# A change to a kernel

A Trainium2 kernel in raw Bass. Each change is traced through the code before it is run; then its result is given, and at the end why.

## The inputs

From the reference program:

~~~python
D_MODEL = 1024
BATCH = 1
SEQ = 1024
DEPTH = 2
DEC_BATCH = 8
DEC_SEQ = 8
PAST_LEN = 4096
PAGE_SIZE = 128
F32 = jnp.float32
EPS = 1e-6
N_EVEN = (DEPTH + 1) // 2
N_ODD = DEPTH // 2
GLA_HEADS = 4
GLA_DK = 64
GLA_DV = 128
GLA_RANK = 16
GLA_TAU = 16.0
GLA_CHUNK = 64
GLA_QK = GLA_HEADS * GLA_DK
GLA_VW = GLA_HEADS * GLA_DV
MLA_HEADS = 8
MLA_NOPE = 64
MLA_ROPE = 32
MLA_V = 64
MLA_QK = MLA_NOPE + MLA_ROPE
MLA_VW = MLA_HEADS * MLA_V
Q_LORA = 384
KV_LORA = 256
ROPE_THETA = 10000.0
Q_BLOCK = 128
EVEN_SPLITS = (GLA_QK, GLA_QK, GLA_VW, GLA_VW, GLA_RANK, Q_LORA, KV_LORA, MLA_ROPE, MLA_VW)
EVEN_IN = sum(EVEN_SPLITS)
EVEN_MIX = GLA_VW + MLA_VW
D_RNN = 1280
RNN_BLOCKS = 10
RNN_BW = D_RNN // RNN_BLOCKS
CONV_W = 4
LRU_C = 8.0
kernel_name = 'hybrid_gla_mla_rglru_step'
~~~

The reference program's inputs, by name, type and shape:

~~~text
x_prompt: float32 [1, 1024, 1024]
x_sample: float32 [8, 8, 1024]
state_gla: float32 [1, 8, 4, 64, 128]
cache_ckv: float32 [1, 320, 128, 256]
cache_kr: float32 [1, 320, 128, 32]
state_rglru_h: float32 [1, 8, 1280]
state_rglru_conv: float32 [1, 8, 3, 1280]
page_table: int32 [8, 32]
ln_even: float32 [1, 1024]
w_in_even: float32 [1, 1024, 2736]
gla_w_f2: float32 [1, 16, 256]
gla_b_f: float32 [1, 256]
gla_out_norm: float32 [1, 128]
mla_q_norm: float32 [1, 384]
mla_kv_norm: float32 [1, 256]
mla_w_uq: float32 [1, 384, 768]
mla_w_ukv: float32 [1, 256, 1024]
mla_qh_norm: float32 [1, 96]
mla_kh_norm: float32 [1, 96]
w_out_even: float32 [1, 1024, 1024]
ln_odd: float32 [1, 1024]
w_in_odd: float32 [1, 1024, 2560]
conv_w: float32 [1, 4, 1280]
conv_b: float32 [1, 1280]
rg_w_a: float32 [1, 10, 128, 128]
rg_b_a: float32 [1, 1280]
rg_w_x: float32 [1, 10, 128, 128]
rg_b_x: float32 [1, 1280]
rg_lambda: float32 [1, 1280]
w_out_odd: float32 [1, 1280, 1024]
~~~

## The kernel

This version passes the check below. Parts that the changes do not touch are left out, as marked.

~~~python
from contextlib import ExitStack
import itertools
import numpy as np
import concourse.bass as bass
from concourse import mybir
F32 = mybir.dt.float32
F32R = mybir.dt.float32r
I32 = mybir.dt.int32
ALU = mybir.AluOpType
ACT = mybir.ActivationFunctionType
X = mybir.AxisListType.X
EPS = 1e-6
# ... lines 13 to 19 left out
PT = SEQ // P
TILES = PT + 1
# ... lines 22 to 28 left out
QW = HG * DK
# ... lines 30 to 48 left out
def rows(t):
    return P if t < PT else NS
# ... lines 51 to 68 left out
        self.dve_steps = Steps(self.sem("dve_steps"))
# ... lines 70 to 137 left out
def split_high(act, high, whole):
    return act.activation(high, whole, ACT.Copy)
def split_low(dve, low, whole, high):
    return dve.tensor_tensor(low, whole, high.bitcast(F32), ALU.subtract)
def norm_project_even(c, d, src, constants_of, xh, xl, gla_in, qm, km, et):
# ... lines 143 to 151 left out
    with ExitStack() as ctx:
# ... lines 153 to 191 left out
        before = {u: n for n, (u, _, _) in enumerate(spilled)}
# ... lines 193 to 203 left out
        with nc.Block() as block:
# ... lines 205 to 388 left out
            def _(act):
# ... lines 390 to 397 left out
                def norm(t):
# ... lines 399 to 401 left out
                    act.activation(xn[t % 2][0:rows(t), :], xs[t % NX][0:rows(t), :], ACT.Copy,
# ... lines 403 to 416 left out
                def keep_v(t):
# ... lines 418 to 422 left out
                    act.activation(v[:, t, :], pz[t % 2][:, 0, :], ACT.Copy).then_inc(kept, 1)
# ... lines 424 to 460 left out
                for u, (b, i) in enumerate(units):
# ... lines 462 to 473 left out
                    elif b == Q:
# ... lines 475 to 477 left out
                        act.activation(dst[:, 0:2 * third].rearrange("p (a n) -> p a n", a=2), z[:, 0:2, 0:third],
                                       ACT.Copy, scale=scale)
                        act.activation(dst[:, 2 * third:], z[:, 2, 0:TOK - 2 * third], ACT.Copy, scale=scale)\
# ... lines 481 to 491 left out
                    else:
# ... lines 493 to 501 left out
                        if i < PT:
                            act.activation(dst, z[:, 0, 0:w], ACT.Silu if b == GA else ACT.Copy).then_inc(kept, 1)
# ... lines 504 to 510 left out
                        if (b, i) == (GA, 0):
                            act.wait_ge(fa_turned, TILES)
                            step(act, act.activation(fa[:, 0:SEQ], fat[0], ACT.Copy))
                            act.activation(fa[:, SEQ:], fat[1], ACT.Copy).then_inc(fa_kept, 1)
# ... lines 515 to 522 left out
def gla(c, d, big, ga, v, qk, qm, km, et, cqk, lat, wuq):
    first_sem = len(c.own)
    nc = c.nc
    with ExitStack() as ctx:
# ... lines 527 to 531 left out
        k_tok = c.sb(ctx, "k_tok", [P, 2, QW])
        S = c.sb(ctx, "S", [P, 4, 2, DV])
# ... lines 534 to 540 left out
        pa, pk = [z[:, 0:2, :] for z in pak], pak[0][:, 2:4, :].rearrange("p a n -> p (a n)")
# ... lines 542 to 544 left out
        a_kept, inter_made = c.sem("a_kept"), c.sem("gla_inter_made")
        k_made, k_kept = c.sem("k_made"), c.sem("k_kept")
        u_made, s_made = c.sem("u_made"), c.sem("s_made")
# ... lines 548 to 550 left out
        state_out = c.shared("gla_state_out")
        wq_in = c.shared("mla_wq_in")
        q_zeroed, ga_scaled = c.sem("q_zeroed"), c.sem("ga_scaled")
        tile_in = [c.sem(f"gla_tile_in{i}") for i in range(3)]
        o_summed, o_rooted = c.sem("o_summed"), c.sem("o_rooted")
        latents_squared = c.sem("latents_squared")
        NC = NCH + NB
        def out_of(t):
            return pos[:, t % 2, :, 0:2 * DV].rearrange("p a (i n) -> p a i n", i=2)
        def turned_of(t):
            return pos[:, t % 2, 0, :].rearrange("p (h n) -> p h n", h=HG)
        def heads_of(ap):
            return ap.rearrange("p (i a) n -> p a i n", a=2)
        with nc.Block() as block:
            @block.sync
            def _(sp):
                for dst, name in ((cm, "gla_causal"), (cms, "gla_causal_s"), (rm, "gla_rows")):
                    sp.dma_start(dst[:, :], d[name]).then_inc(masks_in, 16)
                for t in range(TILES):
                    r = rows(t)
                    sp.dma_start(ga[0:r, t, :], d["ga"][cols(t), :]).then_inc(tile_in[t // 3], 16)
                    sp.dma_start(cqk[0:r, t, :], d["cqk"][cols(t), :]).then_inc(tile_in[t // 3], 16)
                sp.dma_start(S0[:, :, :, :], d["state_gla"]).then_inc(gla_in, 16)
                for part in tile_in:
                    sp.wait_ge(part, 96)
                sp.dma_start(wuq[:, :, :], d["mla_w_uq"].rearrange("(k p) n -> p k n", p=P)).then_inc(wq_in, 16)
                sp.dma_start(d["kr_p"].rearrange("(t p) n -> p t n", p=P), cqk[:, 0:PT, QL + KVL:]).then_inc(state_out, 16)
                sp.dma_start(d["kr_s"], cqk[0:NS, PT, QL + KVL:]).then_inc(state_out, 16)
                sp.wait_ge(s_made, 2 * NC)
                sp.dma_start(d["gla_state"][:, 0], S[:, NCH % 4, :, :]).then_inc(state_out, 16)
                sp.dma_start(d["gla_state"][:, 1:], S0[:, :, :, :]).then_inc(state_out, 16)
            @block.tensor
            def _(pe):
                def scores(t):
                    if t >= 1:
                        pe.wait_ge(k_kept, t)
                    for h in range(HG):
                        w = HALVES[h % 2]
                        mm = pe.matmul(pa[h % 2][0:rows(t), h // 2, 0:rows(t)], km[w, h // 2, cols(t)],
                                       qm[w, h // 2, cols(t)], start=True, stop=True)
                    for i in range(2):
                        mm = pe.transpose(pk[0:rows(t), i * P:(i + 1) * P], qk[:, 2 + i, cols(t)],
                                          c.ident[:, :])
                    mm.then_inc(k_made, 1)
                def updates(t):
                    pe.wait_ge(k_kept, t + 1)
                    for par in range(2):
                        n = 2 * t + par
                        if n >= 2:
                            pe.wait_ge(s_made, 2 * (n - 1))
                        s = slice(par * CH, par * CH + CH)
                        for h in range(HG):
                            w = HALVES[h % 2]
                            mm = pe.matmul(pu[n % 2][w, h // 2, :], k_tok[s, t % 2, h * DK:(h + 1) * DK],
                                           v[s, t, h * DV:(h + 1) * DV], start=True, stop=True)
                        mm.then_inc(u_made, 1)
                def turn(t):
                    pe.wait_ge(o_done, t + 1)
                    for h in range(HG):
                        mm = pe.transpose(turned_of(t)[:, h, 0:rows(t)], o[0:rows(t), t % 2, h * DV:(h + 1) * DV],
                                          c.ident[0:rows(t), 0:rows(t)])
                    mm.then_inc(x_made, 1)
                scores(0)
                updates(0)
                for t in range(PT):
                    scores(t + 1)
                    po = out_of(t)
                    pe.wait_ge(a_kept, t + 1)
                    if t >= 2:
                        pe.wait_ge(x_kept, t - 1)
                    for h in range(HG):
                        pe.matmul(po[:, h % 2, h // 2, :], a_sb[:, t % 2, h, :], v[:, t, h * DV:(h + 1) * DV],
                                  start=(h < 2), stop=True, skip_group_check=True)
                    pe.wait_ge(s_made, 2 * (2 * t + 1))
                    for par in range(2):
                        n = 2 * t + par
                        if n:
                            for i in range(2):
                                for a, w in enumerate(HALVES):
                                    mm = pe.matmul(po[HALVES[par], a, i, :],
# ... lines 631 to 640 stand in the diff
                pe.wait_ge(x_kept, PT - 1)
                pe.wait_ge(gla_in, 16)
                for i in range(2):
                    for b in range(NB):
                        for a, w in enumerate(HALVES):
                            mm = pe.matmul(po[0:NS, a, i, :], qz[w, i, b, :], S0[w, b, i, :],
                                           start=(i == 0 and b == 0), stop=True, skip_group_check=True)
                mm.then_inc(inter_made, 1)
                pe.wait_ge(inter_made, 1)
                for h in range(HG):
                    mm = pe.matmul(po[0:NS, h % 2, h // 2, :], a_sb[0:NS, PT % 2, h, 0:NS], v[0:NS, PT, h * DV:(h + 1) * DV],
                                   start=False, stop=True, skip_group_check=True)
                mm.then_inc(o_made, 1)
                turn(PT - 1)
                pe.wait_ge(zk_made, 1)
                for b in range(NB):
                    n = NCH + b
                    pe.wait_ge(s_made, 2 * (n - 1))
                    for h in range(HG):
                        w = HALVES[h % 2]
                        mm = pe.matmul(pu[n % 2][w, h // 2, :], kz[:, b, h * DK:(h + 1) * DK],
                                       v[0:NS, PT, h * DV:(h + 1) * DV], start=True, stop=True)
                    mm.then_inc(u_made, 1)
                turn(PT)
            @block.gpsimd
            def _(pool):
                pool.memset(qz[:, :, :, :], 0.0).then_inc(q_zeroed, 1)
                def gates(t):
                    g4 = ga[0:rows(t), t, :].rearrange("p (h n) -> p h n", h=HG)
                    pool.wait_ge(tile_in[t // 3], 96)
                    pool.tensor_tensor(g4, g4, over(c.out_norm[0:rows(t), :], 1, HG), ALU.mult).then_inc(ga_scaled, 1)
                gates(0)
                gates(1)
                for t in range(TILES):
                    if t + 2 < TILES:
                        gates(t + 2)
                    r = r4[0:rows(t), t, :]
                    pool.wait_ge(o_summed, t + 1)
                    c.pool_steps(pool, pool.tensor_scalar(r, r, EPS, None, ALU.add))
                    c.inverse_root(pool, r).then_inc(o_rooted, 1)
                pool.wait_ge(latents_squared, 1)
                c.pool_steps(pool, pool.tensor_scalar(lat[:, 0:PT, 0:2], lat[:, 0:PT, 0:2], EPS, None, ALU.add))
                c.pool_steps(pool, pool.tensor_scalar(lat[0:NS, PT:, 0:2], lat[0:NS, PT:, 0:2], EPS, None, ALU.add))
                for m in (lat[:, 0:PT, 0:2], lat[0:NS, PT:, 0:2]):
                    c.pool_steps(pool, pool.tensor_tensor(m, m, over(c.mhalf[0:m.shape[0], :], 1, m.shape[1])
# ... lines 686 to 693 stand in the diff
                        c.act_steps(act, act.activation(csq[0:r, 0:b - a], cqk[0:r, t, a:b], ACT.Square,
                                                        scale=n ** -0.5, accum_out=lat[0:r, t, i:i + 1]))
                    if t == PT:
                        act.sem_inc(latents_squared, 1)
                    act.wait_ge(o_made, t + 1)
                    if t >= 1:
                        act.wait_ge(o_summed, t)
                    act.activation(sq[0:r, :].rearrange("p (a n) -> p a n", a=2),
                                   pos[0:r, t % 2, :, 0:2 * DV], ACT.Square,
                                   scale=DV ** -0.5).then_inc(o_squared, 1)
                    if t >= 1:
                        act.wait_ge(x_made, t)
                        act.activation(big[:, 0:4, cols(t - 1)], turned_of(t - 1), ACT.Copy).then_inc(x_kept, 1)
                act.wait_ge(x_made, TILES)
                act.activation(big[:, 0:4, cols(PT)], turned_of(PT)[:, :, 0:NS], ACT.Copy).then_inc(x_kept, 1)
            @block.vector
            def _(dve):
                step = c.dve_steps
                dve.wait_ge(masks_in, 48)
                def keep(t):
                    r = rows(t)
                    dve.wait_ge(k_made, t + 1)
                    if t >= 2:
                        dve.wait_ge(o_made, t - 1)
                    mask = cm if t < PT else cms
                    step(dve, dve.scalar_tensor_tensor(out=a_sb[0:r, t % 2, 0:HG:2, 0:r], in0=pa[0][0:r, :, 0:r],
                                                       scalar=3e38, in1=over(mask[0:r, :], 1, 2),
                                                       op0=ALU.min, op1=ALU.mult))
# ... lines 722 to 730 stand in the diff
                        dve.wait_ge(s_made, 2 * n)
                    if NCH > n >= 4:
                        dve.wait_ge(o_made, (n - 4 + 1) // 2 + 1)
                    for i in range(2):
                        if n == 0:
                            dve.tensor_copy(S[:, 1, i, :], pu[0][:, i, :]).then_inc(s_made, 1)
                            continue
                        old = S[:, n % 4, i, :] if n < NCH else S0[:, n - NCH, i, :]
                        new = S[:, (n + 1) % 4, i, :] if n < NCH else old
                        dve.scalar_tensor_tensor(out=new, in0=old, scalar=et[:, i, n:n + 1],
                                                 in1=pu[n % 2][:, i, :], op0=ALU.mult, op1=ALU.add)\
                           .then_inc(s_made, 1)
                def sums(t):
                    r = rows(t)
                    dve.wait_ge(o_squared, t + 1)
                    dve.tensor_reduce(r4[0:r, t, :], sq[0:r, :].rearrange("p (h n) -> p h n", h=HG), X, ALU.add)\
                       .then_inc(o_summed, 1)
                def finish(t):
                    r = rows(t)
                    dve.wait_ge(o_rooted, t + 1)
                    dve.wait_ge(ga_scaled, t + 1)
                    if t >= 2:
                        dve.wait_ge(x_made, t - 1)
                    ov = heads_of(o[0:r, t % 2, :].rearrange("p (h n) -> p h n", h=HG))
                    step(dve, dve.tensor_tensor(ov, out_of(t)[0:r],
                                                over(r4[0:r, t, :].rearrange("p (a i) -> p a i", a=2), 3, DV), ALU.mult))
                    dve.tensor_tensor(o[0:r, t % 2, :], o[0:r, t % 2, :], ga[0:r, t, :], ALU.mult).then_inc(o_done, 1)
                keep(0)
                state(0)
                state(1)
                for t in range(PT):
                    keep(t + 1)
                    if t >= 1:
                        finish(t - 1)
                    sums(t)
                    if t == 0:
                        dve.wait_ge(q_zeroed, 1)
                        for b in range(NB):
                            last = dve.tensor_copy(qz[:, :, b, b * NT:(b + 1) * NT],
                                                   qk[:, 0:2, SEQ + b * NT:SEQ + (b + 1) * NT])
                        last.then_inc(z_made, 1)
                    if t + 1 < PT:
                        state(2 * t + 2)
                        state(2 * t + 3)
                dve.wait_ge(gla_in, 16)
                dve.wait_ge(k_kept, TILES)
                for b in range(NB):
                    last = dve.tensor_scalar(kz[:, b, :], k_tok[0:NS, PT % 2, :], rm[:, b:b + 1], None, ALU.mult)
                last.then_inc(zk_made, 1)
                finish(PT - 1)
                sums(PT)
                dve.wait_ge(o_made, TILES)
                for b in range(NB):
                    state(NCH + b)
                finish(PT)
    c.retire(first_sem)
def rotate(dve, step, out, x, a, b, rot, each=False):
    n, h = x.shape[1], ROPE // 2
    def r(lo, hi):
        return rot[:, :, lo:hi] if each else over(rot[:, lo:hi], 1, n)
    step(dve, dve.tensor_tensor(a, x, r(0, ROPE), ALU.mult))
    step(dve, dve.tensor_tensor(b[:, :, 0:h], x[:, :, h:], r(ROPE, ROPE + h), ALU.mult))
    step(dve, dve.tensor_tensor(b[:, :, h:], x[:, :, 0:h], r(ROPE + h, 2 * ROPE), ALU.mult))
    return dve.tensor_tensor(out, a, b, ALU.add)
def mla_heads(c, d, cqk, lat, QT, QS, KT, VB, wuq):
    first_sem = len(c.own)
    nc = c.nc
    with ExitStack() as ctx:
        wukv = c.sb(ctx, "wukv", [P, 2, HM * (NOPE + VD)])
        cT = c.sb(ctx, "cT", [P, 2, 5, P])
        q = c.sb(ctx, "q", [P, 2, HM, QKD])
        k = c.sb(ctx, "k", [P, 2, HM, QKD])
        sqq = c.sb(ctx, "sqq", [P, HM, QKD])
        sqk = c.sb(ctx, "sqk", [P, HM, NOPE])
        rqk = c.sb(ctx, "rqk", [P, 2, 2, HM])
        krr = c.sb(ctx, "krr", [P, TILES, ROPE])
        ta = c.sb(ctx, "ta", [P, HM, ROPE])
        tb = c.sb(ctx, "tb", [P, HM, ROPE])
        pt = c.ps(ctx, "mla_pt", [P, HM, P])
        pq = c.ps(ctx, "mla_pq", [P, 2, 512])
# ... lines 811 to 824 left out
        with nc.Block() as block:
# ... lines 826 to 893 left out
            def _(act):
                act.wait_ge(state_out, 64)
                def latents(t):
# ... lines 897 to 899 left out
                    act.activation(cT[:, t % 2, :, 0:rows(t)], pt[:, 0:5, 0:rows(t)], ACT.Copy).then_inc(ct_kept, 1)
                def heads(t):
                    act.wait_ge(q_turned, t + 1)
                    act.activation(QT[:, :, cols(t)] if t < PT else QS[:, :, :], ph[0:QKD, :, 0:rows(t)], ACT.Copy)\
                       .then_inc(QT_kept, 1)
                    if t < PT:
                        act.wait_ge(k_turned, t + 1)
                        act.activation(KT[:, :, cols(t)], pt[0:QKD, :, 0:rows(t)], ACT.Copy).then_inc(KT_kept, 1)
                latents(0)
                for t in range(TILES):
# ... lines 910 to 917 left out
                    act.activation(four(q[0:r, t % 2]), pq4, ACT.Copy)
# ... lines 919 to 921 left out
                    if t < PT:
                        act.activation(VB[0:r, t, :].rearrange("p (a h w) -> p a h w", a=2, w=VD),
                                       kv4(r)[:, :, :, NOPE:], ACT.Copy)
                    act.activation(four(sqk[0:r, :, :]), kv4(r)[:, :, :, 0:NOPE], ACT.Square, scale=QKD ** -0.5)
                    act.activation(four(k[0:r, t % 2, :, 0:NOPE]), kv4(r)[:, :, :, 0:NOPE], ACT.Copy).then_inc(kv_kept, 1)
# ... lines 927 to 977 left out
def prompt_attention(c, d, big, QT, KT, VB, gbT, wk, nmask):
# ... lines 979 to 1005 left out
    with ExitStack() as ctx:
# ... lines 1007 to 1034 left out
        with nc.Block() as block:
# ... lines 1036 to 1104 left out
            def _(act):
                for n, (i, h) in enumerate(units):
# ... lines 1107 to 1117 left out
                    for at in parts[n]:
                        if at % 2 == 0:
                            _, lo, hi = order[at]
                            act.wait_ge(turned, at + 1)
                            act.activation(prT[:, n % 4, lo:hi, :], pt[at % 2][:, 0:hi - lo, :], ACT.Copy).then_inc(kept_act, 1)
# ... lines 1123 to 1171 left out
def page_queries(c, d, QS, wk, nmask, WQ, qhl, QR, M, ACC, table, rotp, cp, kr, pages_in):
    first_sem = len(c.own)
    nc = c.nc
    with ExitStack() as ctx:
# ... lines 1176 to 1193 left out
        with nc.Block() as block:
# ... lines 1195 to 1252 left out
            def _(act):
                step = c.act_steps
                act.wait_ge(pe_done, 1)
                act.activation(wkT[:, :, :], p4[0:NOPE, :, :], ACT.Copy).then_inc(act_done, 1)
                act.wait_ge(pe_done, 3)
                step(act, act.activation(ckT[:, :, :], pc[:, 0:2, :], ACT.Copy))
                act.activation(krT[:, :], pc[0:ROPE, 2, :], ACT.Copy).then_inc(act_done, 1)
                act.wait_ge(parts_made, 1)
                act.activation(WQ[:, 1].rearrange("p k s a n -> p (k s a) n")[:, :, 0:HM // 2 * NOPE],
                               WQ[:, 0].rearrange("p k s a n -> p (k s a) n")[:, :, 0:HM // 2 * NOPE], ACT.Copy)
# ... lines 1263 to 1316 left out
def paged(c, d, WQ, qhl, QR, M, ACC, table, rotp, cp, kr, pages_in, w_first):
# ... lines 1318 to 1336 left out
    with ExitStack() as ctx:
# ... lines 1338 to 1358 left out
        pk = [c.ps(ctx, f"pg_k{i}", [P, 2, 512]) for i in range(2)]
# ... lines 1360 to 1372 left out
        def spread_in(b):
            return po[:, P:P + HQ] if b < NB - 1 else pk[0][:, 0, 0:HQ]
        def ended(p):
            return [(b, p - NPG * (b + 1)) for b in range(NB) if 0 <= p - NPG * (b + 1) < LAST]
        with nc.Block() as block:
# ... lines 1378 to 1421 left out
            def _(pe):
# ... lines 1423 to 1442 left out
                def expand(p):
# ... lines 1444 to 1449 left out
                    for a in range(2):
                        for m, (w, s) in enumerate(((ch, 0), (ch, 1), (cl, 0))):
                            for k in range(2):
                                mm = pe.matmul(pk[p % 2][:, a, 0:WIDE + HQ // 2], w[:, p % CS, k, :], WQ[:, b % 2, k, s, a, :],
# ... lines 1454 to 1502 left out
            def _(act):
                def keep_keys(g):
                    act.wait_ge(kr_turned, g + 1)
                    if g >= 2:
                        act.wait_ge(roped, g - 1)
                    act.activation(krT[:, g % 2, :], turned_keys, ACT.Copy).then_inc(krT_kept, 1)
                def high(p):
# ... lines 1510 to 1512 left out
                    act.activation(ch[:, p % CS, :, :], pc[p % 2][:, :, :], ACT.Copy).then_inc(high_kept, 1)
                def squares(p):
# ... lines 1515 to 1518 left out
                    act.activation(sq[:, p % 2, :, :].rearrange("p (a h) w -> p a (h w)", a=2), pk[p % 2][:, :, 0:WIDE],
# ... lines 1520 to 1522 left out
                    act.activation(s1[:, b % 2, l, :].rearrange("p (a n) -> p a n", a=2), pk[p % 2][:, :, WIDE:WIDE + HQ // 2],
                                   ACT.Copy).then_inc(scores_kept, 1)
                def after(b, l):
# ... lines 1526 to 1532 left out
                    if l == AT["keep"]:
# ... lines 1534 to 1536 left out
                        act.activation(av[:, :], po[:, 0:KVL + 1], ACT.Copy).then_inc(values_kept, 1)
                high(0)
                high(1)
                for p in range(NPAGES + LAST):
                    if p + 2 < NPAGES:
                        if p == 2:
                            keep_keys(0)
                        if p % GP == 2:
                            keep_keys(p // GP + 1)
# ... lines 1546 to 1681 left out
def finish_even(c, d, big, wk, ACC, w, w_first, residual, result, gain, first):
# ... lines 1683 to 1686 left out
    with ExitStack() as ctx:
# ... lines 1688 to 1702 left out
        py = [c.ps(ctx, f"out0_py{i}", [P, 2, 512]) for i in range(2)]
# ... lines 1704 to 1716 left out
        with nc.Block() as block:
# ... lines 1718 to 1811 left out
            def _(act):
# ... lines 1813 to 1824 left out
                for t in range(TILES):
# ... lines 1826 to 1835 left out
                    act.activation(xn[0:r, :], y[0:r, t % 2, :], ACT.Copy, scale=ri[0:r, t:t + 1]).then_inc(normed, 1)
# ... lines 1837 to 1892 left out
def rglru_and_out(c, d, xh, xl, x, yT, first, w8, w, residual, result):
    nc = c.nc
    HIST = CW - 1
    with ExitStack() as ctx:
# ... lines 1897 to 1924 left out
        u_made, g_made, gate_made, gates = c.sem("u_made_o"), c.sem("g_made"), c.sem("gate_made"), c.sem("gates")
# ... lines 1926 to 1955 left out
        with nc.Block() as block:
# ... lines 1957 to 2032 left out
            def _(pe):
                with pe.Fori(0, RB // 2) as i:
                    for s in range(2):
                        n = 2 * i + s
                        for z, kept, made in ((0, u_kept, u_made), (1, g_kept, g_made)):
# ... lines 2038 to 2094 left out
            def _(act):
# ... lines 2096 to 2105 left out
                def block_of(i, s, then=False):
                    n = 2 * i + s
                    act.wait_ge(u_made, n + 1)
                    act.wait_ge(y_made, n + 2)
                    act.activation(us[:, :, HIST:], pz[0][:, 2, last:last + NS].rearrange("p (b q) -> p b q", b=NB), ACT.Copy)\
                       .then_inc(prep, 1)
                    act.activation(two_thirds(up[:, HIST:]), pz[0][:, 0:2, 0:third], ACT.Copy)
                    act.activation(up[:, HIST + 2 * third:], pz[0][:, 2, 0:last], ACT.Copy).then_inc(u_kept, 1)
# ... lines 2114 to 2285 left out
        both = outer.enter_context(ExitStack())
# ... lines 2287 to 2431 left out
~~~

## The check

Each version is built for the chip and then run in the instruction-level simulator with its race detector on. The run must end, and the outputs must be finite and agree with the reference within bounds. A version can fail by a data race, a semaphore race, a deadlock, NaN or inf, wrong values, a read of memory that it has not written, or a refusal by the build. The simulator fills memory that was never written with NaN and refuses most reads of bytes that still belong to an earlier tile.

## Change 1, to the kernel above

~~~diff
--- before.py
+++ after.py
@@ -631,10 +631,10 @@
                                                    qk[w, i, t * P + par * CH:t * P + par * CH + CH],
                                                    S[w, n % 4, i, :], start=False, stop=True, skip_group_check=True)
                     mm.then_inc(o_made, 1)
+                    if t + 1 < PT:
+                        updates(t + 1)
                     if t >= 1:
                         turn(t - 1)
-                    if t + 1 < PT:
-                        updates(t + 1)
                 pe.wait_ge(a_kept, PT + 1)
                 pe.wait_ge(z_made, 1)
                 po = out_of(PT)
@@ -686,8 +686,17 @@
                                                           .broadcast_to(list(m.shape)), ALU.pow))
             @block.scalar
             def _(act):
+                def keep_keys(t):
+                    act.wait_ge(k_made, t + 1)
+                    if t >= 2:
+                        act.wait_ge(u_made, 2 * (t - 1))
+                    act.wait_ge(a_kept, t + 1)
+                    act.activation(k_tok[0:rows(t), t % 2, :], pk[0:rows(t), :], ACT.Copy).then_inc(k_kept, 1)
+                keep_keys(0)
                 for t in range(TILES):
                     r = rows(t)
+                    if t + 1 < TILES:
+                        keep_keys(t + 1)
                     act.wait_ge(tile_in[t // 3], 96)
                     for i, (a, b) in enumerate(((0, QL), (QL, QL + KVL), (QL + KVL, QL + KVROW))):
                         n = (QL, KVL, QKD)[i]
@@ -722,9 +731,6 @@
                     dve.scalar_tensor_tensor(out=a_sb[0:r, t % 2, 1:HG:2, 0:r], in0=pa[1][0:r, :, 0:r], scalar=3e38,
                                              in1=over(mask[0:r, :], 1, 2), op0=ALU.min, op1=ALU.mult)\
                        .then_inc(a_kept, 1)
-                    if t >= 2:
-                        dve.wait_ge(u_made, 2 * (t - 1))
-                    dve.tensor_copy(k_tok[0:r, t % 2, :], pk[0:r, :]).then_inc(k_kept, 1)
                 def state(n):
                     dve.wait_ge(u_made, n + 1)
                     if n:
~~~

### Trace

1. Hunks in order.
 - PE loop: `updates(t + 1)` moves ahead of `turn(t - 1)`. Touched: k_tok, v, pu, o, pos, with k_kept, s_made, u_made, o_done, x_made.
 - ACT: a new `keep_keys(t)` waits on k_made, u_made and a_kept, copies pk to k_tok, and increments k_kept. It runs at 0 before the loop and at t+1 in each trip below TILES.
 - DVE `keep`: the u_made wait and the pk copy go.

2. Operands: ACT reads PSUM and writes SBUF, both legal. The output `k_tok[0:rows(t), t % 2, :]` is 2*128 = 256 columns wide, as is `pk`, flattened from `pak[0][:, 2:4, :]`. The pak and pu allocations are left out. The shape, slot and partition range equal those of the removed copy. Every k_kept increment now comes from ACT, in its strict FIFO.

3. Do ACT and DVE meet in the bank of `pak[0]`? pa[0] and pk share that tensor. In keep(t), DVE reads pa[0] under `step(...)`, then pa[1] with `.then_inc(a_kept, 1)`. ACT waits `a_kept, t + 1` before reading pk, so both DVE reads have completed. The next DVE read, keep(t+1), waits k_made t+2; that comes from scores(t+1), which itself waits `k_kept, t+1`. ACT's read is therefore complete by then.

4. Could PE overwrite pa while DVE still reads it? scores(t) waits only `k_kept, t`, formerly an increment by DVE itself. Now ACT's increment for tile t-1 follows its wait on a_kept = t, so the chain DVE → ACT → PE covers pa[0], pa[1] and pk. This wait matters, because FIFO order on DVE no longer supplies the link.

5. k_tok reuse: keep_keys(2) waits u_made 2, the end of updates(0), the last reader of slot 0. keep_keys(5) waits 8, the end of updates(3), slot 1. keep_keys(8) waits 14, the end of updates(6), slot 0. On the read side, updates(t) waits `k_kept, t + 1`. DVE's kz loop crosses engines now and has `dve.wait_ge(k_kept, TILES)`, which is 9, the copy of tile 8.

6. Does another DVE access depend on the removed u_made wait? state(n) waits `u_made, n + 1` before reading pu. The a_sb overwrite has `o_made, t - 1`. S reuse has its own o_made wait. None loses an order.

7. First trips, for a cycle. scores(0) gives k_made 1; keep(0) gives a_kept 1; keep_keys(0) gives k_kept 1; updates(0) gives u_made 2. PE trip 0 issues scores(1), k_made 2. DVE finishes state(0) and state(1), s_made 4, then keep(1), a_kept 2. ACT keep_keys(1) gives k_kept 2. PE reaches o_made 1, and updates(1) needs k_kept 2 and s_made 2, then 4: all available.
 ACT's trip 0 square needs only tile data and o_made 1. DVE sums(0) and, after q_zeroed, state(2) and state(3) proceed, s_made 8.

8. Middle trip t=4. PE scores(5) needs k_kept 5, made in ACT trip 3, and gives k_made 6. DVE keep(5) needs o_made 4, from PE trip 3, and gives a_kept 6. ACT keep_keys(5) needs u_made 8, from updates(3) in PE trip 2. It stands before ACT's `x_made, 4` wait, so it does not depend on turn(3).
 PE updates(5) then needs k_kept 6 and s_made 18 and 20. The latter is state(9), in DVE trip 3, fed by updates(4) in PE trip 3. turn(3) needs o_done 4 from finish(3), whose chain is sums(3), o_squared 4 in ACT trip 3, and Pool's root. No edge returns to turn(3). ACT then copies turned tile 3, x_kept 4, which PE trip 5 requires before reusing that pos slot.

9. Does the PE swap expose pos? turn(t-1) still waits o_done t, so DVE has read out_of(t-1), and o_rooted puts that after ACT's square. out_of(t+1) waits x_kept t. Each pu overwrite has its `s_made, 2 * (n - 1)` wait. Moving updates earlier removes none of these.

10. Last trips. At t=7, scores(8) needs k_kept 8, from ACT trip 6. keep(8) needs o_made 7. keep_keys(8) needs u_made 14 and gives k_kept 9. PE has no updates there; turn(6) releases ACT's x_made 7, and x_kept 7 admits out_of(8). In trip 8 ACT makes no key copy: o_made 9, square, then x_made 8. DVE finish(7) gives o_done 8 with o_rooted 8 and needs x_made 6; turn(7) follows. sums(8) needs o_squared 9, which precedes ACT's x_made 8 wait. u_made 16 plus one per kz update feeds state(NCH+b), and turn(8) closes x_made 9.

11. Weighing: no unordered access or cycle appears. The riskiest new access is ACT's pk read beside DVE's pa reads and PE's next scores, closed by `act.wait_ge(a_kept, t + 1)`. The values are the same plain copy. The forecast is a pass.

Verdict before the run: it passes the check (chance of passing: 92 in 100).

### Result

The version passed the check.

## Why change 1 passed

A near version failed with a data race:

~~~text
PsumBankConflict: PSUM bank conflict (core 0): DVE READ(pa0) and the earlier PE WRITE(pa0) both use PSUM bank 0, partitions 0-31, and nothing orders them: the earlier instruction is PE instruction #1515 and engine DVE is only synchronized with PE instructions through #1501.
Prior Instruction I-2657 :  PE Matmult out=[dt.float32@pa0_set+384:[[512, 128], [1, 128]]] in=[dt.float32@ident_set:[[128, 128], [1, 128]], dt.float32@qk_set+3392:[[4352, 128], [1, 128]]] start_tensor_calc=True stop_tensor_calc=True is_transpose=True tile_size=(128, 128) tile_position=(0, 0)  update:S[k_made]++1
[cut]
~~~

From that version to this one:

~~~diff
--- before.py
+++ after.py
@@ -691,4 +691,5 @@
                     if t >= 2:
                         act.wait_ge(u_made, 2 * (t - 1))
+                    act.wait_ge(a_kept, t + 1)
                     act.activation(k_tok[0:rows(t), t % 2, :], pk[0:rows(t), :], ACT.Copy).then_inc(k_kept, 1)
                 keep_keys(0)
~~~

The easiest thing to break was the reuse of `pa0`, which holds both the scores `pa[0]` and the transposed keys `pk`. `scores(t)` on PE waits only `k_kept, t`. Before the change DVE gave that increment after its own reads of `pa[0]` and `pa[1]`. Now ACT gives it, and queue order on DVE no longer covers those reads. `act.wait_ge(a_kept, t + 1)` restores the chain from DVE's reads through ACT's copy to PE's next scores.

The near version lacks that line. Its message names a transpose at `pa0_set+384` reading `qk_set+3392`: with row 4352 = 4 × 1088, 3392 = 3 × 1088 + 128, so it is the second transpose of `scores(1)`. From #1501 to #1515 there are fourteen PE instructions: eight matmuls of `updates(0)`, then four matmuls and two transposes of `scores(1)`. DVE is therefore synchronized only through `scores(0)`, and its read is likely the `pa[0]` read in `keep(0)`.

The message states the rule: same bank and partitions, nothing orders them. The Trainium skill's PSUM page agrees that a TensorE write against a VectorE read in one bank and quadrant collides. The wait also keeps ACT's read of `pk` from overlapping DVE's reads of `pa[0]` for the same tile.

The trace in hindsight. The forecast was right. Steps 3 and 4 decided it: they name the shared tensor, the changed owner of `k_kept`, and the `a_kept` wait that replaces DVE's queue order. The near version's failure is the case step 4 describes. Recounting gives the same values elsewhere: `u_made` 2, 8 and 14 in step 5, `s_made` 18 and 20 in step 8, `x_kept` 7 in step 10. Step 2 left the allocations of `pak` and `pu` open; the message places `pa0` in bank 0 with `pk` inside it, and the passing run settles the swap of `updates` and `turn` for the simulator only. Chip run: not run.

To carry over. When a copy out of a PSUM tensor moves to another engine along with the semaphore that frees that tensor, check that the new engine first waits for every read the old engine's queue order used to place before that increment.
